# Two transformer layers with pooling, three attention branches, gates and gated feed-forward

A Trainium2 kernel in Tile, and a series of changes to it. Each change is traced through the code, then its result is given.

The kernel runs two layers over 512 latent and 256 context tokens, with activations held feature-major and most matmuls built from three products of high and low float32r halves. `Stream` queues jobs that load weights over `nc.sync`, run matmuls on TensorE and post-process on ScalarE and VectorE; `defer`, `need` and `flush` decide when postponed pieces are emitted. Beside the jobs, the generator `ada_all` computes the modulation columns `mods`, and each `next` call emits one slice of that work. Tiles come from tagged pools with few slots, such as one `pv` bank, three `ph` tiles and four `whi` weight tiles. A tile waits for an earlier tile of its tag to be released, and recorded reads and writes order the engines.

## The inputs

The reference program's inputs, by name, type and shape:

~~~text
x: float32 [1, 512, 1024]
c: float32 [1, 1024]
ctx: float32 [1, 256, 1024]
c_ctx: float32 [1024]
ada_w: float32 [2, 1024, 6144]
ada_b: float32 [2, 6144]
norm1_g: float32 [2, 1024]
norm2_g: float32 [2, 1024]
w_in: float32 [2, 1024, 6048]
pool_w: float32 [2, 4, 64, 64]
pool_scale: float32 [2, 256]
na_rpb: float32 [2, 4, 15, 31]
swa_sink: float32 [2, 4]
mla_q_norm: float32 [2, 256]
mla_kv_norm: float32 [2, 128]
mla_w_uq: float32 [2, 256, 384]
mla_w_uk: float32 [2, 128, 4, 64]
mla_w_uv: float32 [2, 128, 4, 64]
w_branch: float32 [2, 4, 256, 1024]
w_out: float32 [2, 1024, 1024]
ffn_w1: float32 [2, 1024, 2816]
ffn_w3: float32 [2, 1024, 2816]
ffn_w2: float32 [2, 2816, 1024]
final_norm_g: float32 [1024]
~~~

## The kernel

This version passes the check below. Parts that the changes do not touch are left out, as marked.

~~~python
from collections import deque
from contextlib import ExitStack
import numpy as np
import concourse.bass as bass
import concourse.tile as tile
from concourse import mybir
from concourse.masks import make_identity
from concourse._compat import with_exitstack
F32 = mybir.dt.float32
F32R = mybir.dt.float32r
I32 = mybir.dt.int32
AF = mybir.ActivationFunctionType
ALU = mybir.AluOpType
AX = mybir.AxisListType
PSUM = bass.MemoryType.PSUM
DRAM = bass.MemoryType.DRAM
D = 1024
NX = 512
NC_ = 256
NT = NX + NC_
KD = D // 128
HID = 2816
NH = HID // 128
PARTS = (8, 7, 7)
GRID_W = 64
PADW = 47
MLA_SCALE = 96 ** -0.5
EPS = 1e-6
O_NA_K, O_NA_V, O_SWA_K, O_SWA_V, O_CKV, O_KR = 0, 256, 512, 640, 768, 896
O_NA_Q, O_SWA_Q, O_CQ, O_POOL, O_GATE = 928, 1184, 1440, 1696, 1952
PL = (0, NX)
PC = (NX, NT)
class Stream:
    def __init__(self):
        self.jobs, self.gen, self.job, self.late = deque(), None, None, []
    def add(self, run, load=None):
        job = {"run": run, "load": load, "w": None, "done": False}
        self.jobs.append(job)
        return job
    def _load(self, job):
        if job["load"]:
            job["w"], job["load"] = job["load"](), None
    def defer(self, us, fn, key=None):
        self.late.append([us, fn, key])
    def need(self, *keys):
        while any(e[2] in keys for e in self.late):
            e = next(e for e in self.late if e[2] in keys)
            self.late.remove(e)
            e[1]()
    def flush(self):
        while self.late:
            self.late.pop(0)[1]()
# ... lines 53 to 71 left out
    def until(self, job, late=True):
        while not job["done"]:
            self.step()
        if late:
            self.flush()
    def drain(self):
        while self.step() is not None:
            pass
        self.flush()
# ... lines 81 to 90 left out
def kernel_body(ctx: ExitStack, tc: tile.TileContext, a: dict, out: bass.AP):
    nc = tc.nc
    cp = ctx.enter_context(tc.tile_pool(name="cp", bufs=1))
    hp = ctx.enter_context(tc.tile_pool(name="hp", bufs=1))
    xp = ctx.enter_context(tc.tile_pool(name="xp", bufs=1))
    wp = ctx.enter_context(tc.tile_pool(name="wp", bufs=1))
    rp = ctx.enter_context(tc.tile_pool(name="rp", bufs=1))
    tp = ctx.enter_context(tc.tile_pool(name="tp", bufs=1))
    pp = ctx.enter_context(tc.tile_pool(name="pp", bufs=1, space=PSUM))
    dp = ctx.enter_context(tc.tile_pool(name="dp", bufs=1, space=DRAM))
    ctx.enter_context(tc.manual_schedule(engines={mybir.EngineType.SP}))
    RBUFS = {"q": 4, "k": 4, "v": 4, "y": 8, "c": 7}
    def big(tag, shape, dtype, name):
        return rp.tile(shape, dtype, tag=tag, name=name, bufs=RBUFS[tag])
    def tmp(shape, dtype, name):
        return tp.tile(shape, dtype, tag="t", name=name, bufs=7)
    def psum(tag, name, n=512):
        return pp.tile([128, 512], F32, tag=tag, name=name, bufs={"mm": 3, "sc": 2, "tr": 2, "pv": 1}[tag])[:, :n]
    def act_copy(o, i, scale=1.0):
        nc.scalar.activation(out=o, in_=i, func=AF.Copy, scale=scale)
    def sub_hi(o, i, hi):
        nc.vector.tensor_tensor(out=o, in0=i, in1=hi.bitcast(F32), op=ALU.subtract)
    def mm3(ps, ah, al, bh, bl, start, stop):
        nc.tensor.matmul(ps, ah, bh, start=start, stop=False)
        nc.tensor.matmul(ps, ah, bl, start=False, stop=False)
        nc.tensor.matmul(ps, al, bh, start=False, stop=stop)
    def split_w(raw, shape, name, tiles=None):
        hi, lo = tiles or (wp.tile(shape, F32R, tag="w" + t, name=name + t, bufs=4) for t in ("hi", "lo"))
# ... lines 119 to 121 left out
    def load_w(src, shape, name, tiles=None):
        raw = wp.tile(shape, F32, tag="wraw", name=name + "r", bufs=3)
        nc.sync.dma_start(raw, src)
        return split_w(raw, shape, name, tiles)
    def slab(w, c0, name, r0=0, kn=KD, keep=None):
        out = []
        for k in range(0, kn, 4):
            n = min(4, kn - k)
            src = w[r0 + 128 * k:r0 + 128 * (k + n), c0:c0 + 128].rearrange("(k p) c -> p k c", p=128)
            tiles = [big(keep, [128, n, 128], F32R, name + t) for t in ("hi", "lo")] if keep else None
            out.append((*load_w(src, [128, n, 128], name, tiles), k, n))
        return out
    def block(src, shape, name):
        tiles = [wp.tile(shape, F32R, tag="wb" + t, name=name + t, bufs=2) for t in ("hi", "lo")]
        return load_w(src, shape, name, tiles)
    st = Stream()
    cur = {"side": 0, "lo": nc.gpsimd, "wants": (1.0, 1.5, 1.0, 1.0)}
    def mm_piece(ps, w, h, piece):
        kn = w[-1][2] + w[-1][3]
        s0, s1 = piece
        for hi, lo, k0, n in w:
            for j in range(n):
                hh, hl = h[k0 + j]
                mm3(ps, hi[:, j, :], lo[:, j, :], hh[:, s0:s1], hl[:, s0:s1], k0 + j == 0, k0 + j == kn - 1)
            ada_run(cur["side"])
            yield n * 3 * (s1 - s0) / 2400
    def feat_job(w, c0, name, pieces, post):
        def run(ws):
            for p in pieces:
                ps = psum("mm", "ps_" + name, p[1] - p[0])
                yield from mm_piece(ps, ws, cur["h"], p)
                post(ps, p)
        return st.add(run, lambda: slab(w, c0, name))
    ident = cp.tile([128, 128], F32, name="ident")
    make_identity(nc, ident)
    ones = cp.tile([128, 128], F32, name="ones")
    nc.vector.memset(ones, 1.0)
    swm = cp.tile([128, 384], F32, name="swm")
    pedge = cp.tile([128, 2, 17], F32, name="pedge")
    sinkb = cp.tile([128, 2, 4], F32, name="sinkb")
    cols = cp.tile([128, 128], F32, name="cols")
    cols2 = cp.tile([128, 18], F32, name="cols2")
    mods = [cp.tile([128, 48, 2], F32, name=f"mod{l}") for l in range(2)]
    csp = cp.tile([128, KD, 4], F32R, name="csp")
    def c_ada(l, b):
        return cols[:, 48 * l + b:48 * l + b + 4]
    def c_norm(which, l, m):
        c0 = 96 + 16 * which + 8 * l + m
        return cols[:, c0:c0 + 4]
    def c_pool(l, i):
        return cols2[:, 2 * l + i:2 * l + i + 1]
    def c_rms(l, n, i):
        c0 = 4 + 2 * l + i if n == 2 else 8 + l
        return cols2[:, c0:c0 + 1]
    def rows_of(src):
        return src.rearrange("l (r c) -> (l r) c", c=128)
    def load_c():
# ... lines 179 to 181 left out
        return cr
    def load_rows(parts):
        rows = tmp([128, 128], F32, "rows")
        n = 0
        for src in parts:
            nc.sync.dma_start(rows[n:n + src.shape[0], :], src)
            n += src.shape[0]
        return rows, n
    def turn_rows(rows, n, dst):
        ps = psum("sc", "ps_rows", n)
        nc.tensor.transpose(ps, rows[:n, :], ident[:n, :n])
        nc.vector.tensor_copy(dst, ps)
    def silu_c(cr):
        ct = tmp([8, 2, 128], F32, "ct")
        nc.scalar.activation(out=ct, in_=cr, func=AF.Tanh, scale=0.5)
        nc.vector.scalar_tensor_tensor(out=ct, in0=ct, scalar=1.0, in1=cr, op0=ALU.add, op1=ALU.mult)
        nc.vector.tensor_scalar(out=ct, in0=ct, scalar1=0.5, scalar2=None, op0=ALU.mult)
        ps = psum("sc", "ps_c", 16)
        for j in range(2):
            nc.tensor.transpose(ps[:, 8 * j:8 * j + 8], ct[:, j, :], ident[:8, :8])
        src = ps.rearrange("p (j k) -> p k j", j=2)
        act_copy(csp[:, :, 0:2], src)
        sub_hi(csp[:, :, 2:4], src, csp[:, :, 0:2])
    def ada_cols(l, b0, src):
        def wide(v):
            return v.rearrange("p (b o) -> p b o", o=1).broadcast_to([128, 4, 2])
        v = mods[l][:, b0:b0 + 4, :]
        nc.vector.tensor_tensor(out=v, in0=src, in1=wide(c_ada(l, b0)), op=ALU.add)
        kind, m = divmod(b0, KD)
        if kind in (1, 4):
            nc.vector.scalar_tensor_tensor(out=v, in0=v, scalar=1.0, in1=wide(c_norm(kind // 4, l, m)), op0=ALU.add, op1=ALU.mult)
        elif kind in (2, 5):
            nc.vector.tensor_scalar(out=v, in0=v, scalar1=0.5, scalar2=None, op0=ALU.mult)
    ada0 = []
    def ada_w(l, b0, k):
        return a["ada_w"][l][128 * k:128 * k + 128, 128 * b0:128 * b0 + 512]
    def ada_all():
        groups = [(0, b) for b in (0, 8, 4, 12, *range(16, 48, 4))] + [(1, b) for b in range(0, 48, 4)]
        steps = [(l, b0, k) for l, b0 in groups for k in range(KD)]
        w = {}
        def prepare(i):
            if i >= len(steps):
                return
            l, b0, k = steps[i]
            if i < len(ada0):
                raw = ada0[i]
            else:
                raw = rp.tile([128, 512], F32, tag="p", name="adaraw", bufs=3)
                nc.sync.dma_start(raw, ada_w(l, b0, k))
            w[i] = [rp.tile([128, 512], F32R, tag=t, name="ada" + t, bufs=3) for t in ("ph", "pl")]
            act_copy(w[i][0], raw)
            eng = nc.gpsimd if i < len(ada0) and i % 3 == 1 else nc.vector
            eng.tensor_tensor(out=w[i][1], in0=raw, in1=w[i][0].bitcast(F32), op=ALU.subtract)
        prepare(0)
        prepare(1)
        yield
        for i, (l, b0, k) in enumerate(steps):
            prepare(i + 2)
            if k == 0:
                ps = psum("tr" if i < len(ada0) else "pv", "ps_ada")
            wh, wl = w.pop(i)
            nc.tensor.matmul(ps[0:4, :], csp[:, k, :], wh, start=(k == 0), stop=False)
            nc.tensor.matmul(ps[0:4, :], csp[:, k, :], wl, start=False, stop=(k == KD - 1))
            yield
            if k == KD - 1:
                row = tmp([4, 512], F32, "adar")
                act_copy(row, ps[0:4, :])
                yield
                ps2 = psum("tr", "ps_adat", 16)
                for j in range(4):
                    nc.tensor.transpose(ps2[:, 4 * j:4 * j + 4], row[:, 128 * j:128 * j + 128], ident[:4, :4])
                red = cp.tile([128, 4, 2], F32, tag="adared", name="adared", bufs=1)
                nc.vector.tensor_reduce(out=red, in_=ps2.rearrange("p (j s c) -> p j c s", s=2, c=2), axis=AX.X, op=ALU.add)
                ada_cols(l, b0, red)
                yield
    ada = ada_all()
    def ada_run(n):
        for _ in range(n):
            if next(ada, 0) == 0:
                return
    def newton(src, n, mean):
        v, y, t = (cp.tile([128, 8], F32, tag=f"nw{c}", name=f"nw{c}", bufs=2)[:, :n] for c in "vyt")
        V = nc.vector
        V.tensor_scalar(out=v, in0=src, scalar1=mean, scalar2=EPS, op0=ALU.mult, op1=ALU.add)
        V.tensor_scalar(out=t.bitcast(I32), in0=v.bitcast(I32), scalar1=1, scalar2=None, op0=ALU.logical_shift_right)
        V.tensor_scalar(out=y.bitcast(I32), in0=t.bitcast(I32), scalar1=-1, scalar2=0x5F3759DF, op0=ALU.mult, op1=ALU.add)
        for _ in range(3):
            V.scalar_tensor_tensor(out=t, in0=y, scalar=-0.5, in1=v, op0=ALU.mult, op1=ALU.mult)
            V.tensor_tensor(out=t, in0=t, in1=y, op=ALU.mult)
            V.scalar_tensor_tensor(out=y, in0=t, scalar=1.5, in1=y, op0=ALU.add, op1=ALU.mult)
        return y
    def square_add(acc, src, first):
        if first:
            nc.scalar.activation(out=acc, in_=src, func=AF.Square)
        else:
            sq = tmp([128, src.shape[1]], F32, "nsq")
            nc.scalar.activation(out=sq, in_=src, func=AF.Square)
# ... lines 279 to 289 left out
    def rstd_rows(dg, n):
        ps = psum("sc", "ps_rstd", n)
        nc.tensor.matmul(ps, ones, dg, start=True, stop=True)
        return ps
    class Norm:
        def __init__(self, l, which, n):
            self.b = (0, 8) if which == 1 else (24, 32)
            self.l = l
            self.acc = big("c", [128, n], F32, "acc")
            self.dg = {}
        def squares(self, m, piece):
            s0, s1 = piece
            square_add(self.acc[:, s0:s1], cur["x"][m][:, s0:s1], m == 0)
        def stats(self, piece):
            s0, s1 = piece
            self.dg[piece] = rstd_diag(self.acc[:, s0:s1], s1 - s0, 1.0 / D)
        def apply(self, piece):
            s0, s1 = piece
            n, cond = s1 - s0, 0 if s0 < NX else 1
            rstd = rstd_rows(self.dg[piece], n)
            for k in range(KD):
# ... lines 311 to 316 left out
    def new_h():
        return [(hp.tile([128, NT], F32R, name=f"hh{k}", tag=f"hh{k}"), hp.tile([128, NT], F32R, name=f"hl{k}", tag=f"hl{k}"))
                for k in range(KD)]
    def new_x(name, n):
        return [xp.tile([128, n], F32, name=f"{name}{k}", tag=f"x{k}") for k in range(KD)]
    def x_half(t, j):
        rows = a["x"][0, 128 * t:128 * t + 128] if t < 4 else a["ctx"][0, 128 * (t - 4):128 * (t - 3)]
        return rows[:, 512 * j:512 * j + 512]
    def transposed(tiles, k, piece, name):
# ... lines 326 to 331 left out
    cr = load_c()
    rows = load_rows([rows_of(a[n]) for n in ("ada_b", "norm1_g", "norm2_g")])
    xt = []
    for t in range(6):
        xt.append([big("y" if t < 4 else "c", [128, 512], F32, "xt") for _ in range(2)])
        for j in range(2):
            nc.sync.dma_start(xt[t][j], x_half(t, j))
    for g in range(2):
        for j in range(2):
            for k in range(KD):
                raw = big("qkv"[k % 3], [128, 512], F32, "ada0")
                nc.sync.dma_start(raw, ada_w(0, 8 * j + 4 * g, k))
                ada0.append(raw)
    nc.sync.dma_start(swm, a["k_swmask"])
    nc.sync.dma_start(pedge, a["k_pool"])
    nc.sync.dma_start(sinkb, a["swa_sink"].rearrange("(o l) h -> o l h", o=1).broadcast_to([128, 2, 4]))
    silu_c(cr)
    turn_rows(*rows, cols)
    ssq = cp.tile([128, 12], F32, tag="ssq", name="ssq")
    for t in range(6):
        for j in range(2):
            sq = tmp([128, 512], F32, "sq")
            col = ssq[:, 2 * t + j:2 * t + j + 1]
            if j == 0:
                nc.scalar.activation(out=sq, in_=xt[t][j], func=AF.Square, accum_out=col)
            else:
                nc.vector.tensor_tensor_reduce(out=sq, in0=xt[t][j], in1=xt[t][j], scale=1.0, scalar=0.0, op0=ALU.mult,
                                               op1=ALU.add, accum_out=col)
    ssum = cp.tile([128, 6], F32, tag="ssum", name="ssum")
    nc.vector.tensor_reduce(out=ssum, in_=ssq.rearrange("p (t j) -> p t j", j=2), axis=AX.X, op=ALU.add)
    r = newton(ssum, 6, 1.0 / D)
    for t in range(6):
        for j in range(2):
            nc.vector.tensor_scalar(out=xt[t][j], in0=xt[t][j], scalar1=r[:, t:t + 1], scalar2=None, op0=ALU.mult)
    xn = new_x("xn", NT)
    def turn_xn(k):
        tiles = [t[k // 4] for t in xt]
        act_copy(xn[k][:, 0:NX], transposed(tiles, k % 4, PL, "ps_xt"))
        nc.vector.tensor_copy(xn[k][:, NX:NT], transposed(tiles, k % 4, PC, "ps_xt"))
    def start_h(k):
        for c, (s0, s1) in enumerate((PL, PC)):
            t = tmp([128, s1 - s0], F32, "nh")
            nc.vector.tensor_scalar(out=t, in0=xn[k][:, s0:s1], scalar1=mods[0][:, 8 + k, c:c + 1],
                                    scalar2=mods[0][:, k, c:c + 1], op0=ALU.mult, op1=ALU.add)
            hi, lo = (t_[:, s0:s1] for t_ in cur["h"][k])
            act_copy(hi, t)
            sub_hi(lo, t, hi)
    ada_run(11)
    for k in range(KD):
        turn_xn(k)
        ada_run(1)
    ada_run(2)
    for k in range(4):
        start_h(k)
    rows2 = load_rows([rows_of(a[n]) for n in ("pool_scale", "mla_q_norm", "mla_kv_norm")]
                      + [a["final_norm_g"].rearrange("(r c) -> r c", c=128)])
    turn_rows(*rows2, cols2)
    norm = None
    for l in range(2):
        last = l == 1
        w_in = a["w_in"][l]
        pieces = (PL,) if last else (PL, PC)
        split = ((0, 256), (256, 512)) if last else (PL, PC)
        TQ = NX if last else NT
        vst = dp.tile([NT, 384], F32, name=f"vst{l}")
        merged = [None] * KD
        mh = [None] * KD
        def pair(tag, n, name):
            return [big(tag, [128, n], F32R, name + t) for t in "hl"]
        kr = cp.tile([128, 6, 32], F32, name="kr", tag="kr")
        def tm_jobs():
            ps = []
            def load(k):
                raw = wp.tile([128, 416], F32, tag="wraw", name="tmr", bufs=3)
                for o, c0, n in ((0, O_NA_V, 256), (256, O_SWA_V, 128), (384, O_KR, 32)):
                    nc.sync.dma_start(raw[:, o:o + n], w_in[128 * k:128 * k + 128, c0:c0 + n])
                return split_w(raw, [128, 416], "tm")
            def run(k, w):
                if k == 0:
                    ps.extend(psum(("mm", "mm", "mm", "sc", "sc", "tr" if last else "pv")[t], "ps_tm", 416) for t in range(6))
                hh, hl = cur["h"][k]
                for t in range(6):
                    c = slice(128 * t, 128 * t + 128)
                    mm3(ps[t], hh[:, c], hl[:, c], w[0], w[1], k == 0, k == KD - 1)
                yield 18 * 416 / 2400
                if k == KD - 1:
                    for t in range(6):
                        v = tmp([128, 416], F32, "tmv")
                        act_copy(v, ps[t])
                        nc.vector.tensor_copy(kr[:, t, :], v[:, 384:416])
                        nc.scalar.dma_start(vst[128 * t:128 * t + 128, :], v[:, 0:384])
            return [st.add(lambda w, k=k: run(k, w), lambda k=k: load(k)) for k in range(KD)]
        def load_v(src_fn, wait, key):
            raw = big("c", [128, 6, 2, 64], F32, "vraw")
            vs = []
            def halves():
                for e in range(2):
                    v = big("v", [128, 6, 128], F32R, "v")
# ... lines 430 to 432 left out
            def load():
                src_fn(raw.rearrange("p t h d -> p t (h d)"))
                st.defer(6.0, halves, key)
            st.defer(wait, load, key)
            return vs
        def na_v(pr, wait):
            def src(flat):
                lat = vst[0:NX, 128 * pr:128 * pr + 128].rearrange("(r c) d -> c r d", c=GRID_W)
                for i in range(3):
                    nc.scalar.dma_start(flat[:, i, :], lat[8 + 16 * i:24 + 16 * i])
                nc.scalar.dma_start(flat[0:64, 3, :], lat[0:8])
                nc.scalar.dma_start(flat[64:128, 3, :], lat[56:64])
                nc.scalar.dma_start(flat[:, 4:6, :], vst[NX:NT, 128 * pr:128 * pr + 128].rearrange("(t p) d -> p t d", p=128))
            return load_v(src, wait, f"nav{pr}")
        def swa_v():
            return load_v(lambda flat: nc.scalar.dma_start(flat, vst[:, 256:384].rearrange("(t p) d -> p t d", p=128)), 0.0, "swv")
        def pool_job(i, ys):
            y, w_ = [], []
            def weights():
                if not w_:
                    if i == 1:
                        st.need("pool0")
                    wr = tmp([128, 128], F32, "pwr")
                    nc.vector.memset(wr, 0.0)
                    for g in range(2):
                        nc.sync.dma_start(wr[64 * g:64 * g + 64, 64 * g:64 * g + 64], a["pool_w"][l, 2 * i + g])
                    w_.extend(cp.tile([128, 128], F32R, tag="pw" + t, name="pw" + t) for t in "hl")
                    act_copy(w_[0], wr)
                    sub_hi(w_[1], wr, w_[0])
                return w_
            def post(ps, piece):
                s0, s1 = piece
                n = s1 - s0
                if s0 == 0:
                    y.extend(pair("y", TQ, "yp"))
                    ys.append(y)
                b0 = big("v", [128, 528], F32, "pb")
                nc.vector.memset(b0[:, 0:8], 0.0)
                nc.vector.memset(b0[:, n + 8:n + 16], 0.0)
                act_copy(b0[:, 8:n + 8], ps)
                prev, lo, hi, both = b0, 1, n + 16, (1, 3)[i]
                for j in range((2, 4)[i]):
                    dst = big("k", [128, 528], F32, "pb")
                    rows = slice(0, 128) if j < both else slice(64, 128)
                    if j == 0:
                        x0, x1 = prev[:, 0:hi - 1], prev[:, 1:hi]
                    else:
                        q = 1 << (j - 1)
                        lo, hi = lo + q, hi - q
                        x0, x1 = prev[rows, lo - q:hi - q], prev[rows, lo + q:hi + q]
                    nc.vector.tensor_tensor(out=dst[rows, lo:hi], in0=x0, in1=x1, op=ALU.add)
                    if j >= both:
                        nc.vector.tensor_copy(dst[0:64, 8:n + 8], prev[0:64, 8:n + 8])
                    prev = dst
                m = big("v", [128, n], F32, "pm")
                u = b0[:, 8:n + 8]
                nc.vector.scalar_tensor_tensor(out=m, in0=prev[:, 8:n + 8], scalar=pedge[:, i, 16:17], in1=u, op0=ALU.mult, op1=ALU.subtract)
                for e, c0 in ((0, 0), (8, n - 8)):
                    c = slice(c0, c0 + 8)
                    nc.vector.tensor_tensor(out=m[:, c], in0=prev[:, c0 + 8:c0 + 16], in1=pedge[:, i, e:e + 8], op=ALU.mult)
                    nc.vector.tensor_tensor(out=m[:, c], in0=m[:, c], in1=u[:, c], op=ALU.subtract)
                mhi, mlo = y[0][:, s0:s1], y[1][:, s0:s1]
                def halves():
                    w = weights()
                    act_copy(mhi, m)
                    sub_hi(mlo, m, mhi)
                    st.defer(5.0, lambda: project_(w), f"pool{i}")
                def project_(w):
                    ps2 = psum("pv", "ps_pw", n)
                    mm3(ps2, w[0], w[1], mhi, mlo, True, True)
                    sc = c_pool(l, i)
                    nc.scalar.activation(out=mhi, in_=ps2, func=AF.Copy, scale=sc)
                    nc.vector.scalar_tensor_tensor(out=mlo, in0=ps2, scalar=sc, in1=mhi.bitcast(F32), op0=ALU.mult, op1=ALU.subtract)
                st.defer(10.0, halves, f"pool{i}")
            return feat_job(w_in, O_POOL + 128 * i, "pool", pieces, post)
        def gate_job(i, y, m, before=None):
            def load():
                return (slab(w_in, O_GATE + D * i + 128 * m, "gate"),
                        block(a["w_branch"][l, i][:, 128 * m:128 * m + 128].rearrange("(k p) c -> p k c", p=128), [128, 2, 128], "wb"))
            def run(w):
                if i == 0 and m == 0:
                    st.need("pool0", "pool1")
                if before:
                    before(m)
                if i == 0:
                    merged[m] = xp.tile([128, TQ], F32, tag=f"x{m}", name="mg")
                if i == 3:
                    mh[m] = pair("qkvc"[m // 2], TQ, "mh")
                for s0, s1 in pieces:
                    n = s1 - s0
                    pg = psum("mm", "ps_gate", n)
                    yield from mm_piece(pg, w[0], cur["h"], (s0, s1))
                    py = psum("mm", "ps_y", n)
                    for k in range(2):
                        mm3(py, w[1][0][:, k, :], w[1][1][:, k, :], y[k][0][:, s0:s1], y[k][1][:, s0:s1], k == 0, k == 1)
                    t = tmp([128, n], F32, "gt")
                    nc.scalar.activation(out=t, in_=pg, func=AF.Tanh, scale=0.5)
                    mg = merged[m][:, s0:s1]
                    if i == 0:
                        nc.vector.scalar_tensor_tensor(out=mg, in0=t, scalar=1.0, in1=py, op0=ALU.add, op1=ALU.mult)
                    else:
                        nc.vector.scalar_tensor_tensor(out=t, in0=t, scalar=1.0, in1=py, op0=ALU.add, op1=ALU.mult)
                        nc.vector.tensor_tensor(out=mg, in0=mg, in1=t, op=ALU.add)
                    if i == 3:
                        act_copy(mh[m][0][:, s0:s1], mg)
                        sub_hi(mh[m][1][:, s0:s1], mg, mh[m][0][:, s0:s1])
                    yield 6 * n / 2400
            return st.add(run, load)
        def stat(name):
            return cp.tile([128, 1], F32, tag=name, name=name, bufs=4)
        def p_tile():
            return rp.tile([128, NT], F32, tag="p", name="p", bufs=3)
        def neg(mx, scale=-1.0):
            nm = stat("nm")
            nc.vector.tensor_scalar(out=nm, in0=mx, scalar1=scale, scalar2=None, op0=ALU.mult)
            return nm
# ... lines 549 to 553 left out
        def attend(heads):
            def turn(ps, ch, res):
# ... lines 556 to 561 left out
                for g0 in range(0, len(jobs), 4):
# ... lines 563 to 567 left out
                    ph, pl = (rp.tile([128, 512], F32R, tag=t, name=t, bufs=3)[:, :n] for t in ("ph", "pl"))
                    act_copy(ph, tr)
                    sub_hi(pl, tr, ph)
                    probs.append((ph, pl))
                    yield W_TR
                res.append((ch, where, probs))
            def product(ch, where, probs, out):
# ... lines 575 to 584 left out
            for tiles, chunks, out in [*heads, (None, None, None)]:
                ps, res = [], []
                if tiles:
                    ps.append(tiles[0]())
                    yield W_T0
                if before:
                    p0, ch, o = before
                    yield from turn(p0, ch(p0), res)
                if tiles:
                    ps.append(tiles[1]())
                    yield W_T1
                if before:
                    product(*res[0], o)
                    yield W_PV
                before = (ps, chunks, out)
        def two_heads(y, head_of, view):
            box = []
            def out(e, acc):
                if e == 0:
                    box.append(rp.tile([128, 256], F32, tag="yf", name="yf", bufs=2))
# ... lines 605 to 613 left out
        def nat_view(c0):
            return lambda t, f: (t[:, c0:c0 + 256], f)
        def grid_view(half):
            return lambda t, f: (t[:, 0:NX].rearrange("p (r c) -> p c r", c=GRID_W)[:, 32 * half:32 * half + 32, :],
                                 f.rearrange("p (c r) -> p c r", r=8))
# ... lines 619 to 622 left out
        FULL, LOW, HIGH = slice(0, 128), slice(0, 64), slice(64, 128)
# ... lines 624 to 667 left out
        def new_k(n):
            return [big("k", [128, NT], F32R, "k") for _ in range(n)]
        def new_q():
            return [big("q", [128, TQ], F32R, "q") for _ in range(2)]
        def na_q_job(pr):
            q = []
            def post(ps, piece):
                if not q:
                    q.extend(new_q())
                split_q(ps, piece, q, True)
# ... lines 678 to 685 left out
        NA_BLK = ((0, 192, 0), (64, 256, 1), (192, 256, 1), (320, 192, 2))
        def na_bias(hd, nam):
# ... lines 688 to 693 left out
            def add():
                for v, (j0, nj) in enumerate(((8, 24), (0, 32), (0, 24))):
                    nc.vector.tensor_tensor(out=bt[:, v, :nj, :], in0=raw[:, :, j0:j0 + nj].rearrange("p r j -> p j r"),
                                            in1=nam[:, v, :nj, :], op=ALU.add)
            st.defer(6.0, add, f"bias{hd // 2}")
            return bt
        def na_heads(k, q, v, bias, y):
# ... lines 701 to 720 left out
            def vt(e, i):
                return v[e][:, i, :]
# ... lines 723 to 767 left out
        def swa_heads(g, kd, kl, q, v, y):
            def tile_p(e, b):
# ... lines 770 to 777 left out
                m1, m2 = stat("mx"), stat("mx2")
                m0 = 0 if b else 128
                nc.vector.tensor_tensor_reduce(out=p[:, :nk], in0=sl, in1=swm[:, m0:m0 + nk], scale=1.0, scalar=-3.0e38,
                                               op0=ALU.add, op1=ALU.max, accum_out=m1)
# ... lines 782 to 791 left out
            def of(e, half):
                def chunks(ps):
                    order = (4, 5, 0, 1, 2) if half == 0 else (4, 5, 2, 3, 1)
                    return [(v[:, j, :], FULL, [(i, c[j]) for i, (_, c) in enumerate(ps) if j in c]) for j in order]
                return [lambda b=b: tile_p(e, b) for b in (2 * half, 2 * half + 1)], chunks
# ... lines 797 to 803 left out
        def slab_uq(pr):
            raw = wp.tile([128, 2, 2, 96], F32, tag="wraw", name="uqr", bufs=3)
            nc.sync.dma_start(raw.rearrange("p k h c -> p k (h c)"),
                              a["mla_w_uq"][l][:, 192 * pr:192 * pr + 192].rearrange("(k p) c -> p k c", p=128))
            wh, wl = (wp.tile([128, 2, 2, 128], F32R, name="wq" + t, tag="w" + t, bufs=4) for t in ("hi", "lo"))
# ... lines 809 to 825 left out
        def rope_rows_job(kt):
            def run(_):
                kt.extend([new_k(2), new_k(2)])
                for s0, s1 in (PL, PC):
                    ps = psum("mm", "ps_kr", s1 - s0)
                    for i in range(s0 // 128, s1 // 128):
                        nc.tensor.transpose(ps[0:32, 128 * i - s0:128 * i - s0 + 128], kr[:, i, :], ident)
                    for e in range(2):
                        act_copy(kt[e][0][64:96, s0:s1], ps[0:32])
                    for e in range(2):
                        sub_hi(kt[e][1][64:96, s0:s1], ps[0:32], kt[e][0][64:96, s0:s1])
                    yield (s1 - s0) / 1200
            return st.add(run)
        def rms_jobs(c0, dst, pieces_, name):
            box, acc_ = [], {}
            def keep(i, ps, piece):
# ... lines 842 to 854 left out
                def stats():
                    dg = rstd_diag(acc, n, 1.0 / (128 * len(box)))
                    def rest():
                        rstd = rstd_rows(dg, n)
                        for j, b in enumerate(box):
# ... lines 860 to 864 left out
                            sub_hi(lo, f, hi)
                    st.defer(2.5, rest)
                st.defer(2.0, stats)
            jobs = [feat_job(w_in, c0 + 128 * i, name, pieces_, lambda ps, p, i=i: keep(i, ps, p)) for i in range((1, 2)[name == "cq"])]
            return jobs[-1], box
        def mla_q_job(pr, tab, cq):
            qs = []
            def run(wq):
                for e in range(2):
                    q = new_q()
                    qs.append(q)
                    for s0, s1 in pieces:
                        n = s1 - s0
                        ps = psum("mm", "ps_uq", n)
                        for k in range(2):
                            mm3(ps, wq[0][:, k, e, :], wq[1][:, k, e, :], cq[k][0][:, s0:s1], cq[k][1][:, s0:s1], k == 0, k == 1)
                        src = ps[0:96]
                        if s0 == 0:
                            f, t = tmp([128, 512], F32, "qf"), tmp([128, 512], F32, "qt")
                            nc.vector.tensor_tensor(out=f[0:96], in0=ps[0:96], in1=tab[0:96], op=ALU.mult)
                            nc.vector.tensor_tensor(out=t[64:96], in0=ps[96:128], in1=tab[96:128], op=ALU.mult)
                            nc.vector.tensor_tensor(out=f[64:96], in0=f[64:96], in1=t[64:96], op=ALU.add)
                            src = f[0:96]
                        act_copy(q[0][0:96, s0:s1], src)
                        sub_hi(q[1][0:96, s0:s1], src, q[0][0:96, s0:s1])
                        yield 6 * n / 2400
            return st.add(run, lambda: slab_uq(pr)), qs
        def mla_k_job(pr, ck, kt):
            def run(wk):
                for s0, s1 in (PL, PC):
                    ps = psum("mm", "ps_uk", s1 - s0)
                    mm3(ps, wk[0], wk[1], ck[0][:, s0:s1], ck[1][:, s0:s1], True, True)
                    for e in range(2):
                        r = slice(64 * e, 64 * e + 64)
                        act_copy(kt[e][0][0:64, s0:s1], ps[r])
                        sub_hi(kt[e][1][0:64, s0:s1], ps[r], kt[e][0][0:64, s0:s1])
                    yield 3 * (s1 - s0) / 2400
            return st.add(run, lambda: load_w(a["mla_w_uk"][l].rearrange("c h d -> c (h d)")[:, 128 * pr:128 * pr + 128], [128, 128], "uk"))
        def mla_v_job(ck, vs):
            def run(wv):
                vs.extend(big("v", [128, 6, 128], F32R, "v") for _ in range(4))
                for t0 in range(0, 6, 2):
                    ps = psum("mm", "ps_uv").rearrange("p (t c) -> p t c", t=2)
                    for t in range(2):
                        c = slice(128 * (t0 + t), 128 * (t0 + t) + 128)
                        mm3(ps[:, t, :], ck[0][:, c], ck[1][:, c], wv[0], wv[1], True, True)
                    for e in range(4):
                        act_copy(vs[e][:, t0:t0 + 2, 0:64], ps[:, :, 64 * e:64 * e + 64])
                    for e in range(4):
                        sub_hi(vs[e][:, t0:t0 + 2, 64:128], ps[:, :, 64 * e:64 * e + 64], vs[e][:, t0:t0 + 2, 0:64])
                    yield 6 * 256 / 2400
            return st.add(run, lambda: load_w(a["mla_w_uv"][l].rearrange("c h d -> c (h d)"), [128, 256], "uv"))
        def mla_heads(qs, kt, v, y):
            def qk3(ps, e, c0, k0, n):
                mm3(ps, qs[e][0][0:96, c0:c0 + 128], qs[e][1][0:96, c0:c0 + 128], kt[e][0][0:96, k0:k0 + n],
                    kt[e][1][0:96, k0:k0 + n], True, True)
# ... lines 921 to 936 left out
            def of(e, half):
                return ([lambda b=b: tile_p(e, b) for b in (2 * half, 2 * half + 1)],
                        lambda ps: [(v[e][:, j, :], FULL, [(0, 128 * j), (1, 128 * j)]) for j in (4, 5, 0, 1, 2, 3)])
# ... lines 940 to 944 left out
            return heads
        def mix():
            nam = big("c", [128, 3, 32, 8], F32, "nam")
            nc.sync.dma_start(nam, a["k_namask"])
            y_pool = []
            bias, v = [], []
            def after_tm():
                v.extend((na_v(0, 0.0), na_v(1, 20.0)))
                rope_keys()
                cur["lo"] = nc.gpsimd
            cur["lo"] = nc.vector
            if not last:
                tm = tm_jobs()
                for k in range(4):
                    st.until(tm[k], False)
                    ada_run(5)
                for k in range(4, KD):
                    start_h(k)
                jobs = [pool_job(i, y_pool) for i in range(2)]
                jq0, q0 = na_q_job(0)
                st.until(tm[-1], False)
                after_tm()
                st.until(jobs[1], False)
            else:
                jobs = [pool_job(i, y_pool) for i in range(2)]
                jq0, q0 = na_q_job(0)
                st.until(jobs[0], False)
                norm.stats(PC)
                st.until(jobs[1], False)
                norm.apply(PC)
                tm = tm_jobs()
# ... lines 976 to 984 left out
            for m in range(4):
                g = gate_job(0, y_pool, m)
            st.need("bias0", "nav0")
            st.drive(attend(na_heads(k0, q0, v0, bias[0:2], y_na[0])))
            jk, k1 = na_k_job(1)
# ... lines 990 to 999 left out
            for m in range(5, KD):
                g = gate_job(0, y_pool, m)
            st.need("bias1", "nav1")
            st.drive(attend(na_heads(k1, q1, v1, bias[2:4], y_na[1])))
            st.until(g)
# ... lines 1005 to 1009 left out
            for m in range(6):
                gate_job(1, y_na, m)
            st.need("swv")
            heads = [h for g, q in enumerate((qs0, qs1)) for h in swa_heads(g, ks[g], ks[2 + g], q, vs[g], y_swa[g])]
            st.drive(attend(heads))
# ... lines 1015 to 1043 left out
        def turn_x(m):
            if m == 0:
                cur["x"] = []
            x = xp.tile([128, TQ], F32, name="x", tag=f"x{m}")
# ... lines 1048 to 1057 left out
        def before(m):
            if m:
                turn_x(m - 1)
            if not last and m % 2 == 1 and m < 7:
                load_x(m // 2 + 1)
        def side_on(_):
            cur["side"] = 0 if last else 2
            if not last:
                load_x(0)
            return
            yield
        st.add(side_on)
        for m in range(KD):
            gate_job(3, y_mla, m, before)
        def side_one(_):
            cur["side"] = 0 if last else 1
            turn_x(KD - 1)
            return
            yield
        st.add(side_one)
        def project_jobs(w, name, h_, b, new_norm, first, rest, r0=0, kn=KD):
            kept = {}
            nm = {}
            def add_x(ps, m, p):
                s0, s1 = p
                c = 0 if s0 < NX else 1
                x = cur["x"][m][:, s0:s1]
                nc.vector.scalar_tensor_tensor(out=x, in0=ps, scalar=mods[l][:, b + m, c:c + 1], in1=x, op0=ALU.mult, op1=ALU.add)
# ... lines 1086 to 1089 left out
            def go(m, w_, ps_):
                for p in ps_:
                    ps = psum("mm", "ps_" + name, p[1] - p[0])
                    yield from mm_piece(ps, w_, h_, p)
                    add_x(ps, m, p)
            def run(m, w_):
                late = new_norm and rest and m >= 4
                if late:
                    kept[m] = w_
                yield from go(m, w_, (first,) if late else (first, *rest))
            def tail(m):
                yield from go(m, kept[m], rest)
                if m == 4:
                    nm[0].stats(first)
# ... lines 1104 to 1106 left out
            for m in range(KD):
                keep = "y" if new_norm and rest and m in (4, 5) else None
                j = st.add(lambda w_, m=m: run(m, w_), lambda m=m, keep=keep: slab(w, 128 * m, name, r0, kn, keep))
            if new_norm and rest:
# ... lines 1111 to 1122 left out
        def first_ffn_job(g):
            def run(w):
                g.append(pair("q", TQ, "g"))
                for i, p in enumerate(split):
                    ps = []
                    for j in range(2):
                        ps.append(psum("mm", "ps_w13", p[1] - p[0]))
                        yield from mm_piece(ps[j], w[j], cur["h"], p)
                        if i == 0:
                            (nm2[0].stats, nm2[0].apply)[j](split[1])
                    swiglu(g[0], *ps, p)
            return st.add(run, lambda: [slab(a[n][l], 0, "w13", keep="y") for n in ("ffn_w1", "ffn_w3")])
        def ffn_jobs(c0, g, j):
            p1 = {}
            def run1(w):
                for p in pieces:
                    p1[p] = psum("mm", "ps_w1", p[1] - p[0])
                    yield from mm_piece(p1[p], w, cur["h"], p)
            def run3(w):
                g.append(pair("qkvc"[j // 2], TQ, "g"))
                for p in pieces:
                    ps = psum("mm", "ps_w3", p[1] - p[0])
                    yield from mm_piece(ps, w, cur["h"], p)
                    swiglu(g[j], p1[p], ps, p)
            st.add(run1, lambda: slab(a["ffn_w1"][l], c0, "w1"))
# ... lines 1148 to 1164 left out
        if not last:
            ada_run(1000)
            cur["side"] = 0
            xst = dp.tile([KD, 128, NX], F32, name="xst")
# ... lines 1169 to 1183 left out
_INS = ["x", "c", "ctx", "c_ctx", "ada_w", "ada_b", "norm1_g", "norm2_g", "w_in", "pool_w", "pool_scale", "na_rpb", "swa_sink",
        "mla_q_norm", "mla_kv_norm", "mla_w_uq", "mla_w_uk", "mla_w_uv", "w_branch", "w_out", "ffn_w1", "ffn_w3", "ffn_w2",
        "final_norm_g"]
_OUTS = [((1, 512, 1024), "float32")]
# ... lines 1188 to 1235 left out
def kernel(**inputs):
# ... lines 1237 to 1244 left out
    for name, arr in arrays.items():
        args[name] = nc.dram_tensor(f"in_{name}_dram", arr.shape, mybir.dt.from_np(arr.dtype), kind="ExternalInput").ap()
    outs = []
    for i, (shape, dtype) in enumerate(_OUTS):
        outs.append(nc.dram_tensor(f"out_{i}_dram", shape, mybir.dt.from_np(np.dtype(dtype)), kind="ExternalOutput").ap())
# ... lines 1250 to 1254 left out
~~~

## The check

Each version is built for the chip and then run in the instruction-level simulator with its race detector on. The run must end, and the outputs must be finite and agree with the reference within bounds. A version can fail by a data race (a PSUM bank conflict among them), a semaphore race, a deadlock, NaN or inf, wrong values, a read of memory that it has not written, or a refusal by the build. The simulator fills memory that was never written with NaN and refuses most reads of bytes that still belong to an earlier tile. Tile gives a tile its slot at its first write; tiles of one tag take their slots in the order in which the code first writes them, while other ready work may be reordered; a deadlock over slots is found when the kernel is built.

## Change 1, to the kernel above

This one passes the check and is taken as given; some later changes start from it.

~~~diff
--- before.py
+++ after.py
@@ -450,8 +450,6 @@
             y, w_ = [], []
             def weights():
                 if not w_:
-                    if i == 1:
-                        st.need("pool0")
                     wr = tmp([128, 128], F32, "pwr")
                     nc.vector.memset(wr, 0.0)
                     for g in range(2):
@@ -496,7 +494,7 @@
                     w = weights()
                     act_copy(mhi, m)
                     sub_hi(mlo, m, mhi)
-                    st.defer(5.0, lambda: project_(w), f"pool{i}")
+                    st.defer(5.0, lambda: project_(w), "pool")
                 def project_(w):
                     ps2 = psum("pv", "ps_pw", n)
                     mm3(ps2, w[0], w[1], mhi, mlo, True, True)
~~~

## Change 2, on top of change 1

~~~diff
--- before.py
+++ after.py
@@ -253,7 +253,6 @@
                 red = cp.tile([128, 4, 2], F32, tag="adared", name="adared", bufs=1)
                 nc.vector.tensor_reduce(out=red, in_=ps2.rearrange("p (j s c) -> p j c s", s=2, c=2), axis=AX.X, op=ALU.add)
                 ada_cols(l, b0, red)
-                yield
     ada = ada_all()
     def ada_run(n):
         for _ in range(n):
@@ -376,7 +375,7 @@
             hi, lo = (t_[:, s0:s1] for t_ in cur["h"][k])
             act_copy(hi, t)
             sub_hi(lo, t, hi)
-    ada_run(11)
+    ada_run(10)
     for k in range(KD):
         turn_xn(k)
         ada_run(1)
@@ -450,6 +449,8 @@
             y, w_ = [], []
             def weights():
                 if not w_:
+                    if i == 1:
+                        st.need("pool0")
                     wr = tmp([128, 128], F32, "pwr")
                     nc.vector.memset(wr, 0.0)
                     for g in range(2):
@@ -501,7 +502,7 @@
                     sc = c_pool(l, i)
                     nc.scalar.activation(out=mhi, in_=ps2, func=AF.Copy, scale=sc)
                     nc.vector.scalar_tensor_tensor(out=mlo, in0=ps2, scalar=sc, in1=mhi.bitcast(F32), op0=ALU.mult, op1=ALU.subtract)
-                st.defer(10.0, halves, f"pool{i}")
+                st.defer(10.0, halves, "pool")
             return feat_job(w_in, O_POOL + 128 * i, "pool", pieces, post)
         def gate_job(i, y, m, before=None):
             def load():
@@ -509,7 +510,7 @@
                         block(a["w_branch"][l, i][:, 128 * m:128 * m + 128].rearrange("(k p) c -> p k c", p=128), [128, 2, 128], "wb"))
             def run(w):
                 if i == 0 and m == 0:
-                    st.need("pool0", "pool1")
+                    st.need("pool")
                 if before:
                     before(m)
                 if i == 0:
@@ -955,7 +956,8 @@
                 tm = tm_jobs()
                 for k in range(4):
                     st.until(tm[k], False)
-                    ada_run(5)
+                    ada_run(5 if k < 2 else 4)
+                ada_run(1)
                 for k in range(4, KD):
                     start_h(k)
                 jobs = [pool_job(i, y_pool) for i in range(2)]
~~~

The change removes the last `yield` of a group in `ada_all`, adjusts the `ada_run` counts, restores `st.need("pool0")`, and uses the key `"pool"` for `halves` and in `gate_job`. Two things are to be checked: whether `ada_cols` fills the `mods[0]` columns before each `start_h` reads them, and whether the single slots of `pwh`, `pwl` and `pv` can change hands in the emitted order.

With the last `yield` gone, `ada_all` stops nine times per group: after eight matmul steps and after the row copy. Call 1 only prepares, so `ada_cols` for blocks 0, 8, 4 and 12 falls in calls 11, 20, 29 and 38, together with the next group's first step. The first `start_h` follows 10 + 8 + 2 = 20 calls and `start_h(4)` follows 39. Both blocks are written in time.

Call 38 also writes step 32 into `ps_ada`, in the one `pv` slot, ahead of every `ps_pw`. Call 39 prepares step 35; step 36 comes after `side_on`, its `ph` tile behind those of the attention heads.

`ps_ada` keeps `pv` until after step 39. The first `project_` waits, its `pwh` stays held, and the second job's `pwh` waits. Without that `y`, `py` of gate job 0 is unwritten and its second `pg` queues behind it in tag `mm`, so gate jobs 0 and 1 keep all four `whi` slots. `slab_uq` gets none, the MLA queries and their `ph` tiles never come, and step 36 waits behind them.

Verdict: it deadlocks.

Result: the version deadlocked.

~~~text
DeadlockException: Deadlock detected!
Tile pwh_1284 (needed by I-1286, InstActivation from kernel.py::110) is waiting for a slot of tag 'pwh' (without tag= or offset=, a tile's tag is its name) of pool 'cp' (bufs=1); all of that tag's slots are held by pwh_1161.
Tile ps_pw_1237 (needed by I-1238, InstMatmult from kernel.py::114) is waiting for a slot of tag 'pv' of pool 'pp' (bufs=1); all of that tag's slots are held by ps_ada_781.
Tile gatehi_1833 (needed by I-1835, InstActivation from kernel.py::110) is waiting for a slot of tag 'whi' of pool 'wp' (bufs=4); all of that tag's slots are held by gatehi_1430, gatehi_1436, gatehi_1609, gatehi_1615.
Tile gater_2028 (needed by I-2029, InstDMACopy from kernel.py::124) is waiting for a slot of tag 'wraw' of pool 'wp' (bufs=3); all of that tag's slots are held by gater_1831, gater_1837, wbr_1845.
[cut]
~~~

## Change 3, to the kernel above

~~~diff
--- before.py
+++ after.py
@@ -253,7 +253,6 @@
                 red = cp.tile([128, 4, 2], F32, tag="adared", name="adared", bufs=1)
                 nc.vector.tensor_reduce(out=red, in_=ps2.rearrange("p (j s c) -> p j c s", s=2, c=2), axis=AX.X, op=ALU.add)
                 ada_cols(l, b0, red)
-                yield
     ada = ada_all()
     def ada_run(n):
         for _ in range(n):
@@ -376,11 +375,11 @@
             hi, lo = (t_[:, s0:s1] for t_ in cur["h"][k])
             act_copy(hi, t)
             sub_hi(lo, t, hi)
-    ada_run(11)
+    ada_run(10)
     for k in range(KD):
         turn_xn(k)
         ada_run(1)
-    ada_run(2)
+    ada_run(1)
     for k in range(4):
         start_h(k)
     rows2 = load_rows([rows_of(a[n]) for n in ("pool_scale", "mla_q_norm", "mla_kv_norm")]
@@ -957,7 +956,8 @@
                 tm = tm_jobs()
                 for k in range(4):
                     st.until(tm[k], False)
-                    ada_run(5)
+                    ada_run(5 if k < 2 else 4)
+                ada_run(1)
                 for k in range(4, KD):
                     start_h(k)
                 jobs = [pool_job(i, y_pool) for i in range(2)]
~~~

The change removes the `yield` after `ada_cols` in `ada_all` and lowers several `ada_run` counts before and during the first layer's `tm_jobs`. Two things are to be checked: whether `ada_cols` for block 8 has written `mods[0]` before the first four `start_h` calls read it, and whether a `ps_ada` tile begun early in `pv` can wait for `ps_tm` without a deadlock.

Without the last `yield` a group takes nine calls, and call 1 only prepares, so `ada_cols` is part of call 20 for block 8 and of call 38 for block 12. Only 10 + 8 + 1 = 19 calls precede `start_h(0)`, which therefore reads column 8 of `mods[0]` unwritten. That fault shows only when instructions execute; slots are settled earlier, at the build.

The loop's 18 calls and `ada_run(1)` reach call 38, which also writes step 32 into `ps_ada`. `ps_tm` leaves `pv` after the eighth `tm` job, so that wait ends. `ps_ada` then holds the one slot until after step 39, while step 35 is prepared only after `side_on`, its `ph` tile behind the attention heads' tiles.

The first `project_` waits for `pv` and keeps `pwh` from the second job. Gate job 0 lacks `y`: its `py` blocks its second `pg` in tag `mm`, and gate jobs 0 and 1 keep the four `whi` slots. `slab_uq` waits for one, so the MLA heads' `ph` tiles never come, and step 35 stands behind them.

Verdict: it deadlocks.

Result: the version deadlocked.

~~~text
DeadlockException: Deadlock detected!
Tile pwh_1282 (needed by I-1284, InstActivation from kernel.py::110) is waiting for a slot of tag 'pwh' (without tag= or offset=, a tile's tag is its name) of pool 'cp' (bufs=1); all of that tag's slots are held by pwh_1153.
Tile ps_pw_1229 (needed by I-1230, InstMatmult from kernel.py::114) is waiting for a slot of tag 'pv' of pool 'pp' (bufs=1); all of that tag's slots are held by ps_ada_781.
Tile gatehi_1825 (needed by I-1827, InstActivation from kernel.py::110) is waiting for a slot of tag 'whi' of pool 'wp' (bufs=4); all of that tag's slots are held by gatehi_1422, gatehi_1428, gatehi_1601, gatehi_1607.
Tile gater_2020 (needed by I-2021, InstDMACopy from kernel.py::124) is waiting for a slot of tag 'wraw' of pool 'wp' (bufs=3); all of that tag's slots are held by gater_1823, gater_1829, wbr_1837.
[cut]
~~~

## Change 4, to the kernel above

~~~diff
--- before.py
+++ after.py
@@ -450,8 +450,6 @@
             y, w_ = [], []
             def weights():
                 if not w_:
-                    if i == 1:
-                        st.need("pool0")
                     wr = tmp([128, 128], F32, "pwr")
                     nc.vector.memset(wr, 0.0)
                     for g in range(2):
~~~

The change removes the `st.need("pool0")` call that `weights()` made for the second pool job, leaving all deferral keys as they were. Two things are to be checked: whether the second job's `pwh` and `pwl` tiles can take their single slots while a first-job `project_` may still be unemitted, and whether `st.need("pool0", "pool1")` in `gate_job` still emits every `project_` before `y` is read.

`pwh` and `pwl` have one slot each in `cp`, held by the first job until its `project_` calls have read them. `defer` appends and `need` takes the first match, so the second job's `act_copy(w_[0], wr)` can now precede the first job's `mm3` in the code. That copy is the tile's first write, so it simply waits for the slot.

The first job's `project_` reads its own `w`, plus `mhi` and `mlo` from its own `halves`, and takes `pv`. Its entries are appended before the second job's with the same 5.0 delay, so its `ps_pw` tiles also come first in `pv`. Nothing it needs depends on the second weights; it may be scheduled ahead of the waiting copy, and the slots are freed.

`halves` and `project_` both carry `f"pool{i}"`. `need` repeats `while any(...)`, so a `project_` appended by a `halves` just run is found on the next pass. `gate_job` calls `st.need("pool0", "pool1")` before its first `mm3(py, ...)`, and both pool jobs are finished by `st.until(jobs[1], False)` earlier. Every write of `y` stands ahead of its read.

Verdict: it passes the check.

Result: the version passed the check.

## Change 5, on top of change 1

~~~diff
--- before.py
+++ after.py
@@ -253,7 +253,6 @@
                 red = cp.tile([128, 4, 2], F32, tag="adared", name="adared", bufs=1)
                 nc.vector.tensor_reduce(out=red, in_=ps2.rearrange("p (j s c) -> p j c s", s=2, c=2), axis=AX.X, op=ALU.add)
                 ada_cols(l, b0, red)
-                yield
     ada = ada_all()
     def ada_run(n):
         for _ in range(n):
@@ -345,6 +344,8 @@
     nc.sync.dma_start(swm, a["k_swmask"])
     nc.sync.dma_start(pedge, a["k_pool"])
     nc.sync.dma_start(sinkb, a["swa_sink"].rearrange("(o l) h -> o l h", o=1).broadcast_to([128, 2, 4]))
+    rows2 = load_rows([rows_of(a[n]) for n in ("pool_scale", "mla_q_norm", "mla_kv_norm")]
+                      + [a["final_norm_g"].rearrange("(r c) -> r c", c=128)])
     silu_c(cr)
     turn_rows(*rows, cols)
     ssq = cp.tile([128, 12], F32, tag="ssq", name="ssq")
@@ -376,7 +377,7 @@
             hi, lo = (t_[:, s0:s1] for t_ in cur["h"][k])
             act_copy(hi, t)
             sub_hi(lo, t, hi)
-    ada_run(11)
+    ada_run(10)
     for k in range(KD):
         turn_xn(k)
         ada_run(1)
@@ -501,7 +502,7 @@
                     sc = c_pool(l, i)
                     nc.scalar.activation(out=mhi, in_=ps2, func=AF.Copy, scale=sc)
                     nc.vector.scalar_tensor_tensor(out=mlo, in0=ps2, scalar=sc, in1=mhi.bitcast(F32), op0=ALU.mult, op1=ALU.subtract)
-                st.defer(10.0, halves, f"pool{i}")
+                st.defer(10.0, halves, "pool")
             return feat_job(w_in, O_POOL + 128 * i, "pool", pieces, post)
         def gate_job(i, y, m, before=None):
             def load():
@@ -509,7 +510,7 @@
                         block(a["w_branch"][l, i][:, 128 * m:128 * m + 128].rearrange("(k p) c -> p k c", p=128), [128, 2, 128], "wb"))
             def run(w):
                 if i == 0 and m == 0:
-                    st.need("pool0", "pool1")
+                    st.need("pool")
                 if before:
                     before(m)
                 if i == 0:
@@ -955,7 +956,8 @@
                 tm = tm_jobs()
                 for k in range(4):
                     st.until(tm[k], False)
-                    ada_run(5)
+                    ada_run(5 if k < 2 else 4)
+                ada_run(1)
                 for k in range(4, KD):
                     start_h(k)
                 jobs = [pool_job(i, y_pool) for i in range(2)]
~~~

The change removes the last `yield` of a group in `ada_all`, adjusts `ada_run` counts, adds an earlier `rows2` load beside the existing one, and keys `halves` and the wait in `gate_job` to `"pool"`. Two things are to be checked: whether `ada_cols` writes `mods[0]` before each `start_h` reads it, and whether the slots of tags `t`, `pwh`, `pwl` and `pv` can be handed on without a deadlock.

A group now takes nine calls after the one preparing call, which puts `ada_cols` for block 8 in call 20 and for block 12 in call 38. The first `start_h` follows 10 + 8 + 2 = 20 calls and `start_h(4)` follows 39, so the columns are written first. Call 38 also opens `ps_ada` in `pv` ahead of every `ps_pw`, unfinished until after `side_on`. That is a second fault, but scheduling stops sooner.

The added `load_rows` first writes a tile of tag `t` by `nc.sync`, behind the 32 `ada0` loads, and `manual_schedule` keeps SP in code order. `ct` in `silu_c` has the same tag, so its first write comes after.

Tag `q` has four slots for `ada0` steps 0, 3, 6, 8, 11, 14 and later ones: step 11 takes step 0's, and step 14 needs step 3's. Step 3's raw tile is freed by `prepare(3)`, which needs a `ph` slot; steps 0, 1 and 2 hold all three until step 0's matmuls. Those read `csp`, made from `ct`, which waits for the added rows, which wait on SP behind step 14.

Verdict: it deadlocks.

Result: the version deadlocked.

~~~text
DeadlockException: Deadlock detected!
Tile adaph_303 (needed by I-305, InstActivation from kernel.py::110) is waiting for a slot of tag 'ph' of pool 'rp' (bufs=3); all of that tag's slots are held by adaph_288, adaph_292, adaph_296.
Tile ada0_170 (needed by I-171, InstDMACopy from kernel.py::342) is waiting for a slot of tag 'q' of pool 'rp' (bufs=4); all of that tag's slots are held by ada0_148, ada0_154, ada0_158, ada0_164.
If the tiles on a line above must be live at the same time, raise bufs= for their tag or give some of them another tag.
  line 1250, in kernel: with tile.TileContext(nc) as tc:
~~~

## Change 6, to the kernel above

~~~diff
--- before.py
+++ after.py
@@ -376,7 +376,7 @@
             hi, lo = (t_[:, s0:s1] for t_ in cur["h"][k])
             act_copy(hi, t)
             sub_hi(lo, t, hi)
-    ada_run(11)
+    ada_run(10)
     for k in range(KD):
         turn_xn(k)
         ada_run(1)
~~~

The change lowers the `ada_run` count before the `turn_xn` loop from 11 to 10 and leaves the generator `ada_all` and all later counts as they are. Two things are to be checked: whether `ada_cols` for block 8 is emitted before the first four `start_h` calls read `mods[0]`, and whether `ada_cols` for block 12 is emitted before the `start_h` calls for `k` from 4 on.

`ada_all` yields once after its first two `prepare` calls and then ten times a group: after eight matmul steps, after the row copy and after `ada_cols`. `ada_cols` for blocks 0, 8, 4 and 12 is therefore emitted by calls 11, 21, 31 and 41. With the diff, 10 + 8 + 2 = 20 calls stand before `start_h(0)`, and call 20 is block 8's `act_copy(row, ps[0:4, :])`.

`start_h(0)` takes `mods[0][:, 8 + k, c:c + 1]` as `scalar1`, which is column 8. Its writer is emitted only by the next call, after the read in the code, so the recorded dependency places the write behind the read. The bytes have never been written; a chip would scale by whatever they held, so real values are at stake too.

The `tm` loop adds 4 × 5 = 20 calls, reaching call 40, the row copy of block 12. Call 41 does not come before `start_h(4)`, which reads column 12 equally early. This is a second instance of the fault, but the `nh` tiles share tag `t` and each is first written by the `tensor_scalar` that reads `mods[0]`, so the read in `start_h(0)` is met first.

Verdict: it reads memory that it has not written, or goes out of bounds.

Result: the version read memory that it had not written, or went out of bounds.

~~~text
RuntimeError: Attempt to read data for sbuf tensor mod0_92 (id: 13) accessed memory that's uninitialized
~~~
